# A change to a kernel

A Trainium2 kernel in raw Bass. Each change is traced through the code before it is run; then its result is given, and at the end why.

## The inputs

From the reference program:

~~~python
D_MODEL = 1024
BATCH = 1
SEQ = 512
DEPTH = 1
PLE_DIM = 256
NSA_HEADS = 8
NSA_KV_GROUPS = 2
NSA_REP = NSA_HEADS // NSA_KV_GROUPS
NSA_HEAD_DIM = 64
NSA_WIDTH = NSA_HEADS * NSA_HEAD_DIM
CMP_BLOCK = 32
CMP_STRIDE = 16
SEL_BLOCK = 64
N_SEL = 16
WINDOW = 512
SEL_Q_CHUNK = 16
MLA_HEADS = 8
Q_LORA = 256
KV_LORA = 128
QK_NOPE = 64
QK_ROPE = 32
V_DIM = 64
MLA_WIDTH = MLA_HEADS * V_DIM
ROPE_THETA = 10000.0
MAX_POS_OFFSET = 4096
D_FF = 2816
CONV_WIDTH = 3
Q_BLOCK = 128
EPS = 1e-6
NEG = -1e30
BIG = 1e9
IN_SIZES = (NSA_WIDTH, 6 * NSA_KV_GROUPS * NSA_HEAD_DIM, 3 * NSA_HEADS, Q_LORA, KV_LORA, QK_ROPE, 2 * D_MODEL)
N_IN = NSA_WIDTH + 6 * NSA_KV_GROUPS * NSA_HEAD_DIM + 3 * NSA_HEADS + Q_LORA + KV_LORA + QK_ROPE + 2 * D_MODEL
DEPTH_2 = 2
CHUNK = 64
N_A = DEPTH_2 // 2
N_B = DEPTH_2 - N_A
HGRN_EXPAND = 128
HGRN_HEADS = D_MODEL // 128
HGRN_FDIM = HGRN_HEADS * HGRN_EXPAND
HGRN_VDIM = D_MODEL // HGRN_HEADS
DIFF_HEADS = D_MODEL // 128
REL_BUCKETS = 32
def setup_inputs(seed=0):
    out = dict(first_inputs(seed))
    for name, value in second_inputs(seed + 1).items():
        if name != "x":
            out[name + "_2"] = value
    return out
def setup_inputs(seed=0):
    import zlib
    import numpy as np
    out = dict(_drawn_inputs(seed))
    spreads = {}
    factors = {'nsa_pos_k': 7.295,
     'nsa_ck_b1': 23.104,
     'nsa_cv_b1': 3.869,
     'mla_g_q': 3.298,
     'b_conv': 3.005,
     'b_norm_pre_2': 5.26,
     'b_norm_post_2': 2.934,
     'b_subln_2': 3.035}
    for name, (base, spread) in spreads.items():
        noise = np.random.default_rng([zlib.crc32(name.encode()), seed]).standard_normal(out[name].shape)
        drawn = base * np.exp(spread * noise) if base else spread * noise
        out[name] = jnp.asarray(drawn.astype(out[name].dtype))
    for name, factor in factors.items():
        out[name] = (out[name] * factor).astype(out[name].dtype)
    return out
~~~

## The kernel

This version passes the check below. Parts that the changes do not touch are left out, as marked.

~~~python
import math
from contextlib import ExitStack
import numpy as np
# ... lines 4 to 9 stand in the diff
ACT = mybir.ActivationFunctionType
AX_X = mybir.AxisListType.X
P = 128
T, D = 512, 1024
TT = T // P
KD = D // P
# ... lines 16 to 19 left out
CMP_L, CMP_S = 32, 16
# ... lines 21 to 24 left out
QK = NOPE + ROPE
O_KV = NH * DH
O_TOK = O_KV + 6 * G2 * DH
NTOK = 3 * NH + QL + KVL + ROPE
O_MERGE = O_TOK + NTOK
FF = 2816
NFF = FF // P
PLE = 256
THETA = 10000.0
HH = D // P
FF2 = 4 * D
NFF2 = FF2 // P
LEVELS = (1, 2, 4, 8, 16, 32, 64)
HW2 = T // 2
# ... lines 39 to 44 stand in the diff
TRI = 1280
STOP = None
def rel_segments():
    half = BUCKETS // 2
# ... lines 49 to 65 left out
    slots = []
# ... lines 67 to 102 left out
    for half in range(2):
# ... lines 104 to 132 left out
GROUPS = [("q", 4, "act"), ("kv01", 2, "act"), ("kv24", 2, "act"), ("kv35", 4, "vec"), ("tok", 8, "vec"),
# ... lines 134 to 136 left out
def group_table():
    at, by, out = 0, {"act": 0, "vec": 0, "conv": 0}, {}
    for name, n, reader in GROUPS:
        out[name] = (at, reader, by[reader])
        at += n
# ... lines 142 to 149 stand in the diff
    return u if u < U_DIFF else J_DIFF + (u - U_DIFF) // 2
def program(nc, t, out):
    with ExitStack() as ctx:
        ctx.enter_context(nc.allow_non_contiguous_dma(reason="a few hundred biases and positions, once"))
        def sb(name, shape, dt=F32):
            return ctx.enter_context(nc.sbuf_tensor(name, shape, dt))
        def sem(name):
# ... lines 157 to 167 stand in the diff
        small = sb("small", [P, 256])
        negh = sb("negh", [P, 8])
        lvmask = sb("lvmask", [P, len(LEVELS), HW2], U8)
        idmask = sb("idmask", [P, T], U8)
        def big(a, n):
            return BIG[:, a:a + n]
# ... lines 174 to 182 left out
        tok = big(14624, TT * NTOK).rearrange("p (t c) -> p t c", t=TT)
# ... lines 184 to 194 left out
        uT = BIG[:, :].rearrange("p (f t) -> p f t", t=T)
# ... lines 196 to 199 left out
        hQ, hF, hK = (big(4096 * i, 4096).rearrange("p (h t) -> p h t", h=HH) for i in range(3))
# ... lines 201 to 206 left out
        qp, ks = PB[:, 3584:4096], PB[:, 4096:4608]
        kst = PB[:, 4608:4608 + 384].rearrange("p (c k) -> p c k", c=3)
# ... lines 209 to 215 stand in the diff
        rbt = PB[0:2 * HH, 4480:4480 + BUCKETS]
        lamt = PB[:, 4608:4864].rearrange("p (a d) -> p a d", a=4)
        stage = PB[:, 0:5 * P].rearrange("p (a c) -> p a c", a=5)
# ... lines 219 to 225 stand in the diff
        pmin, psum_, prec = (small[:, a:a + 12].rearrange("p (b q) -> p b q", b=3) for a in (40, 52, 64))
        oss, orr = (small[:, a:a + 8].rearrange("p (b q) -> p b q", b=2) for a in (76, 84))
# ... lines 228 to 239 left out
        C_GAIN = {"mix": 0, "ffn": 8, "hgrn": 16, "mlp0": 24, "kv": 32, "dq": 40, "mlp1": 48}
        C_GQ, C_GKV, C_BCONV = 56, 58, 59
        NROW = 2 * FF // P
        C_CONV = C_BCONV + NROW
        CUT = 3 * NROW // 2
# ... lines 245 to 251 left out
        ring_full = [sem(f"ring_full{i}") for i in range(RING)]
        ring_used = sem("ring_used")
        consts = sem("consts")
        pool_chain, vec_chain, act_chain = sem("pool_chain"), sem("vec_chain"), sem("act_chain")
        cols_psum, cols_ready = sem("cols_psum"), sem("cols_ready")
        ss_ready, rstd_ready, xn_ready = sem("ss_ready"), sem("rstd_ready"), sem("xn_ready")
        tp_full, ht_act, ht_vec = sem("tp_full"), sem("ht_act"), sem("ht_vec")
# ... lines 259 to 264 stand in the diff
        trig_arg, trig_ready, gates_ready = sem("trig_arg"), sem("trig_ready"), sem("gates_ready")
        hid_psum, hid_ready, kvc_psum, kvc_ready = (sem(s) for s in ("hid_psum", "hid_ready", "kvc_psum", "kvc_ready"))
        cs_psum, cs_shift, cs_exp, cs_prob, pc_psum, pc_ready = (sem(s) for s in (
            "cs_psum", "cs_shift", "cs_exp", "cs_prob", "pc_psum", "pc_ready"))
        s_full, p_biased, p_exp, p_scaled = (sem(s) for s in ("s_full", "p_biased", "p_exp", "p_scaled"))
        pt_psum, pt_act, pt_vec, pv_done, o_evac = (sem(s) for s in ("pt_psum", "pt_act", "pt_vec", "pv_done", "o_evac"))
        mq_psum, mq_copied, mk_copied, mtok_done = (sem(s) for s in ("mq_psum", "mq_copied", "mk_copied", "mtok_done"))
        mt_psum, mt_evac = sem("mt_psum"), sem("mt_evac")
        conv_act, conv_vec, gelu_ready, u_ready = (sem(s) for s in ("conv_act", "conv_vec", "gelu_ready", "u_ready"))
        ps_free["conv"] = conv_vec
        pt_in_psum, ple_pt, gate_psum, gate_ready, eg_ready = (sem(s) for s in (
            "pt_in_psum", "ple_pt", "gate_psum", "gate_ready", "eg_ready"))
        relu_ready = sem("relu_ready")
        lv_ready, lv_psum, lv_masked, hs_ready = (sem(s) for s in ("lv_ready", "lv_psum", "lv_masked", "hs_ready"))
        kst_psum, kst_ready, kvs_psum, state_ready = (sem(s) for s in ("kst_psum", "kst_ready", "kvs_psum", "state_ready"))
        ho_psum, ho_ss, ho_r, on_ready, ot_psum, ot_evac = (sem(s) for s in (
            "ho_psum", "ho_ss", "ho_r", "on_ready", "ot_psum", "ot_evac"))
        rel_out, rel_in, hgz = sem("rel_out"), sem("rel_in"), sem("hgz")
        vec_lam, act_lam, merged = sem("vec_lam"), sem("act_lam"), sem("merged")
# ... lines 284 to 293 stand in the diff
            def __call__(self, ins):
# ... lines 295 to 298 left out
        def stop_at(name):
# ... lines 300 to 317 stand in the diff
            elif name == "nsa_ck_w1":
                n_used += 1
# ... lines 320 to 322 left out
            elif name in ("w_uq", "w_ukv"):
                slot_free.append((mq_psum, TT))
            elif name == "ple":
# ... lines 326 to 342 stand in the diff
            sp.wait_ge(stored, 16)
        @block.gpsimd
        def _(pool):
# ... lines 346 to 484 left out
            norm(5)
# ... lines 486 to 491 stand in the diff
            resid(5)
            if stop_at("diff"):
# ... lines 494 to 497 left out
        def _(act):
# ... lines 499 to 508 left out
            for j in range(3):
                for lo, hi in ((j * NROW, min((j + 1) * NROW, CUT)), (max(j * NROW, CUT), (j + 1) * NROW)):
                    if lo >= hi:
                        continue
                    part, r0 = (1, lo) if lo < CUT else (2, lo - CUT)
                    src = t["w_conv"][0][j].rearrange("(r c) -> r c", c=P)[lo - j * NROW:hi - j * NROW, :]
                    act.dma_start(stage[r0:r0 + hi - lo, part, :], src).then_inc(rows_in, 16)
            for j, name in enumerate(("nsa_pos_k", "nsa_pos_v")):
                for g2 in range(G2):
# ... lines 518 to 523 stand in the diff
                kind = NORMS[n]
                if kind != "raw":
                    k = n if n < 2 else n - 1
                    for tt in range(TT):
# ... lines 528 to 533 left out
                        a.activation(XN[:, tt, :], X[:, tt, :], ACT.Square, scale=float(D) ** -0.5,
# ... lines 535 to 554 stand in the diff
                    act.wait_ge(*((eg_ready, 2 * (tt + 1)) if r == 2 else (y_full, 4 * r + tt + 1)))
# ... lines 556 to 593 left out
            def head_out(base, h):
# ... lines 595 to 601 left out
                for tt in range(TT):
                    if i or tt:
                        act.wait_ge(ho_ss, 4 * i + tt)
                    a.activation(junk[:, :], bank[6][:, tt * P:(tt + 1) * P],
                                 ACT.Square, scale=float(P) ** -0.5,
# ... lines 607 to 613 stand in the diff
            for i, dst in enumerate((kcT, vcT)):
                evac("kv01", i, dst).then_inc(ps_free["act"], 1)
            for i, dst in enumerate((ksT, kwT)):
                evac("kv24", i, dst).then_inc(ps_free["act"], 1)
# ... lines 618 to 620 left out
            a.activation(gates[:, :, :], tok[:, :, 0:3 * NH], ACT.Sigmoid).then_inc(gates_ready, 1)
# ... lines 622 to 670 left out
            for j in range(NFF):
                if j >= 2:
                    act.wait_ge(u_ready, j - 1)
                for s in range(2):
                    f = s * NFF + j
                    wait_group("up", 2 * j + s)
# ... lines 677 to 684 stand in the diff
            norm(2)
# ... lines 686 to 691 stand in the diff
                    a.activation(gate[:, tt, h * HALF:(h + 1) * HALF], bank[2 * tt + h][:, :],
                                 ACT.Sigmoid).then_inc(gate_ready, 1)
            resid(2)
            if stop_at("ple"):
                return
# ... lines 697 to 708 stand in the diff
                    act.wait_ge(kvs_psum, h)
# ... lines 710 to 715 stand in the diff
            def mlp(name, l):
                base = NFF2 * l
                for f in range(NFF2):
                    n = base + f
                    if n >= 2:
# ... lines 721 to 734 stand in the diff
            exp(U_DIFF)
            exp(U_DIFF + 1)
            for h in range(HH + 2):
# ... lines 738 to 743 left out
                if 1 <= h <= HH:
# ... lines 745 to 750 stand in the diff
            norm(6)
            mlp("up1", 1)
            resid(6)
        @block.vector
        def _(vec):
            chain = Chain(vec, vec_chain)
            v = nc.vector
            def norm(n):
                kind = NORMS[n]
                if kind != "raw":
                    k = n if n < 2 else n - 1
                    for tt in range(TT):
# ... lines 763 to 781 stand in the diff
                    vec.wait_ge(yr_ready, 4 * r + tt + 1)
                    for h in range(2):
# ... lines 784 to 786 left out
                        src = gate[:, tt, h * HALF:(h + 1) * HALF] if r == 2 else bank[2 * tt + h][:, :]
# ... lines 788 to 838 left out
                v.tensor_copy(vsw[:, tt, :, :].rearrange("p j c -> p (j c)"), b[:, 0:256]).then_inc(ps_free["vec"], 1)
# ... lines 840 to 843 left out
                v.tensor_copy(tok[:, tt, 256 * s:256 * s + n], b[:, 0:n]).then_inc(ps_free["vec"], 1)
# ... lines 845 to 962 left out
                    v.tensor_tensor(mergedT[:, f, :], b[:, :], gm[:, f, :], ALU.mult).then_inc(ps_free["vec"], 1)
                else:
                    tmp = mtmp2[:, f % 2, :]
                    v.tensor_tensor(tmp, b[:, :], gm[:, KD + f, :], ALU.mult).then_inc(ps_free["vec"], 1)
# ... lines 967 to 973 left out
            for j in range(NFF):
                for s in range(2):
# ... lines 976 to 979 left out
                    for tap, sh in ((1, 1), (0, 2)):
                        ins = v.scalar_tensor_tensor(out=y[:, sh:T], in0=b[:, 0:T - sh], scalar=tapcol(tap, f),
                                                     in1=y[:, sh:T], op0=ALU.mult, op1=ALU.add)
                        if tap:
                            chain(ins)
# ... lines 985 to 997 stand in the diff
                    sl = gate[:, tt, h * HALF:(h + 1) * HALF]
                    v.tensor_tensor(sl, bank[2 * tt + h][:, :], sl, ALU.mult).then_inc(eg_ready, 1)
            resid(2)
# ... lines 1001 to 1010 stand in the diff
                i = base + h
                on = on_d if base else on_h
# ... lines 1013 to 1026 left out
            for h in range(HH):
# ... lines 1028 to 1072 left out
                v.tensor_tensor(ks, hK[:, h, :], sfx, ALU.mult).then_inc(hs_ready, 1)
# ... lines 1074 to 1076 left out
                for c in range(1, 3):
                    vec.wait_ge(state_ready, 3 * h + c)
                    v.scalar_tensor_tensor(out=state[:, c, :], in0=state[:, c - 1, :],
# ... lines 1080 to 1085 stand in the diff
            def mlp(name, l):
                for f in range(NFF2):
                    n = NFF2 * l + f
# ... lines 1089 to 1102 stand in the diff
            for m in range(2 * HH):
                chain(v.memset(bias_master(m)[0:DH, T - DH:T], MASKED))
# ... lines 1105 to 1107 left out
            for h in range(HH + 1):
# ... lines 1109 to 1126 left out
                    turned(J_DIFF + h)
                if h + 1 < HH:
# ... lines 1129 to 1134 stand in the diff
            norm(6)
            mlp("up1", 1)
            resid(6)
        @block.tensor
        def _(pe):
# ... lines 1140 to 1147 stand in the diff
                    pe.wait_ge(ps_free[GT[name][1]], GT[name][2] + i - 3)
                elif i == 0:
                    for e in ("act", "vec"):
                        before = sum(c for nm, c, r in GROUPS if r == e and GT[nm][0] < n)
# ... lines 1152 to 1160 stand in the diff
                else:
# ... lines 1162 to 1174 stand in the diff
                        s = slot(name, i // 2)
                        w = s.rearrange("p (k c) -> p k c", k=KD)
                    b = group(name, i)
                    for k in range(KD):
                        lhs = w[:, k, (i % 2) * P:(i % 2 + 1) * P] if weights is None else weights(s, i, k)
                        ins = m.matmul(b[:, :], lhs, x[:, k, :], start=(k == 0), stop=(k == KD - 1))
                    ins.then_inc(ps_full, 1)
            def token_major(name, i, cols, x, si):
                s = slot(name, si)[:, 0:KD * cols].rearrange("p (k c) -> p k c", k=KD)
                for tt in range(TT):
                    b = group(name, i + tt)
                    for k in range(KD):
# ... lines 1187 to 1192 stand in the diff
                    for j in range(2):
                        k = 2 * i + j
                        for tt in range(TT):
                            for h in range(2):
                                ins = m.matmul(bank[2 * tt + h][:, :], x[:, k, tt * P:(tt + 1) * P],
                                               s[:, j * D + h * HALF:j * D + (h + 1) * HALF],
                                               start=(k == 0), stop=(k == nk - 1))
                            if k == nk - 1:
                                ins.then_inc(s_last, 1)
                    if i < nk // 2 - 1:
                        ins.then_inc(ring_used, 1)
# ... lines 1204 to 1369 left out
            for i in range(16):
# ... lines 1371 to 1379 left out
                ins.then_inc(ps_full, 1)
            pe.wait_ge(merged, KD)
            rows_out("w_o", KD, mergedT, y_full)
# ... lines 1383 to 1398 stand in the diff
            pe.wait_ge(p_in, 16)
            for k in range(2):
                for tt in range(TT):
# ... lines 1402 to 1408 stand in the diff
                for h in range(2):
# ... lines 1410 to 1412 left out
                ins.then_inc(y_full, 1)
            if stop_at("ple"):
                return
            def head_turn(base, h):
                pe.wait_ge(on_ready, base + h + 1)
                if base + h:
                    pe.wait_ge(ot_evac, base + h)
                for tt in range(TT):
# ... lines 1421 to 1432 stand in the diff
            for h in range(HH):
# ... lines 1434 to 1463 left out
                for c in range(TT):
# ... lines 1465 to 1467 left out
                    if c:
                        pe.wait_ge(state_ready, 3 * h + c)
                        ins = m.matmul(dst, qp[:, c * P:(c + 1) * P], state[:, c - 1, :], start=False, stop=True)
# ... lines 1471 to 1491 stand in the diff
                h, mm = divmod(i, 2)
# ... lines 1493 to 1496 left out
            for h in range(HH + 2):
# ... lines 1498 to 1512 left out
                    ins.then_inc(pv_done, 1)
# ... lines 1514 to 1520 stand in the diff
def build(nc, names, tensors, out):
# ... lines 1522 to 1528 left out
def kernel(**inputs):
# ... lines 1530 to 1533 left out
    for name in _INS:
        a = np.ascontiguousarray(inputs[name])
        arrays[f"in_{name}_dram"] = a
        args.append(nc.dram_tensor(f"in_{name}_dram", a.shape, mybir.dt.from_np(a.dtype), kind="ExternalInput").ap())
# ... lines 1538 to 1541 left out
~~~

## The check

Each version is built for the chip and then run in the instruction-level simulator with its race detector on. The run must end, and the outputs must be finite and agree with the reference within bounds. A version can fail by a data race, a semaphore race, a deadlock, NaN or inf, wrong values, a read of memory that it has not written, or a refusal by the build. The simulator fills memory that was never written with NaN and refuses most reads of bytes that still belong to an earlier tile.

## Change 1, to the kernel above

~~~diff
--- before.py
+++ after.py
@@ -4,6 +4,7 @@
 import concourse.bass as bass
 from concourse import mybir
 F32 = mybir.dt.float32
+F32R = mybir.dt.float32r
 I32 = mybir.dt.int32
 U8 = mybir.dt.uint8
 ALU = mybir.AluOpType
@@ -39,6 +40,7 @@
 BUCKETS, MAXDIST = 32, 128
 LAM_INIT = 0.8 - 0.6 * math.exp(-0.3 * 1)
 RING, SLOT = 5, 2048
+RAW, HL = 2, 3
 HALF = D // 2
 QOFF = {3: 0, 2: 512, 0: 896, 1: 1024}
 QORDER = (3, 2, 0, 1)
@@ -142,8 +144,11 @@
         by[reader] += n
     return out
 GT = group_table()
+NEXT = (None, "up", "ple_gate", "hq", "up0", "dk", "up1")
 NORMS = ("mix", "ffn", "raw", "hgrn", "mlp0", "kvq", "mlp1")
+ROWS = {"w_o": KD, "down": NFF, "ple_gate": KD, "h_out": KD, "down0": NFF2, "d_out": KD, "down1": NFF2}
 UNITS_NSA, UNITS_MLA, UNITS_DIFF = 2 * NH, MH, 2 * HH
+TOKEN_MAJOR = ("hi", "hg", "dv")
 J_MLA, J_DIFF = UNITS_NSA, UNITS_NSA + UNITS_MLA
 U_DIFF = J_DIFF
 def job_of(u):
@@ -157,11 +162,21 @@
             return ctx.enter_context(nc.semaphore(name))
         bank = [ctx.enter_context(nc.psum_tensor(f"bank{i}", [P, 512], F32)) for i in range(8)]
         X = sb("X", [P, TT, D])
-        HT = sb("HT", [P, KD, T])
-        ring = sb("ring", [P, RING, SLOT])
         BIG = sb("BIG", [P, 8 * 2048])
-        GM = sb("GM", [P, 8192])
-        PB = sb("PB", [P, 5 * TRI])
+        with ExitStack() as first:
+            def sb1(name, shape):
+                return first.enter_context(nc.sbuf_tensor(name, shape, F32))
+            HT = sb1("HT", [P, KD, T])
+            GM = sb1("GM", [P, 8192])
+            PB = sb1("PB", [P, 5 * TRI])
+            ring = sb1("ring", [P, RING, SLOT])
+        HXh = sb("HXh", [P, KD, T], F32R)
+        HX2h = sb("HX2h", [P, KD, T], F32R)
+        HXl = sb("HXl", [P, KD, T], F32R)
+        HX2l = sb("HX2l", [P, KD, T], F32R)
+        sb("pb_rest", [P, 5 * TRI - KD * T])
+        raw = sb("raw", [P, RAW, SLOT])
+        WHL = sb("WHL", [P, HL, 2, D], F32R)
         GB = sb("GB", [P, D])
         ident = sb("ident", [P, P])
         cols = sb("cols", [P, 300])
@@ -209,7 +224,6 @@
         state = PB[:, 4992:4992 + 384].rearrange("p (c k) -> p c k", c=3)
         dK, dQ = (big(4096 * i, 4096).rearrange("p (h t) -> p h t", h=HH) for i in range(2))
         dV = big(8192, 4096).rearrange("p (t d) -> p t d", t=TT)
-        HT2 = GM[:, 0:4096].rearrange("p (k t) -> p k t", k=KD)
         on_h, on_d = (x.rearrange("p (b t c) -> p b t c", b=2, t=TT) for x in (PB[:, 5376:6400], GM[:, 0:1024]))
         subg = sb("subg", [P, 2, P])
         vec16 = PB[0:2 * HH, 3 * TRI:3 * TRI + 640]
@@ -219,7 +233,7 @@
         junk = sb("junk", [P, P])
         rel_dram = nc.dram_tensor("rel_dram", [2 * HH, P, 641], F32)
         def bias_master(m):
-            return GM[:, 4096 + 512 * m:4608 + 512 * m] if m < 8 else big(12288 + 512 * (m - 8), 512)
+            return GM[:, 512 * m:512 * (m + 1)] if m >= 8 else big(12288 + 512 * m, 512)
         ss, rstd = small[:, 0:4], small[:, 4:8]
         yss, yms, yr = small[:, 8:16], small[:, 16:20], small[:, 20:24]
         mss, mr = small[:, 24:32], small[:, 32:40]
@@ -259,6 +273,8 @@
         y_full, yss_ready, yr_ready = sem("y_full"), sem("yss_ready"), sem("yr_ready")
         t_full, x_ready, gain_in = sem("t_full"), sem("x_ready"), sem("gain_in")
         ps_full = sem("ps_full")
+        w_hi, w_lo, x_hi, x_lo = sem("w_hi"), sem("w_lo"), sem("x_hi"), sem("x_lo")
+        dq_hi, dq_lo = sem("dq_hi"), sem("dq_lo")
         ps_free = {"act": sem("ps_free_act"), "vec": sem("ps_free_vec")}
         mss_ready, mr_ready, mtok_ready = sem("mss_ready"), sem("mr_ready"), sem("mtok_ready")
         mct_psum, mct_ready = sem("mct_psum"), sem("mct_ready")
@@ -284,10 +300,23 @@
         stored = sem("stored")
         slots = weight_slots(t)
         slot_at = {(name, i): n for n, (name, i, _) in enumerate(slots)}
-        full_after, added = [], [0] * RING
+        n0 = slot_at["up", 0]
+        def place(n):
+            return n % RING if n < n0 else (n - n0) % RAW
+        full_after, added, before, held = [], [0] * RING, [], {}
         for n, (_, _, parts) in enumerate(slots):
-            added[n % RING] += 16 * len(parts)
-            full_after.append(added[n % RING])
+            added[place(n)] += 16 * len(parts)
+            full_after.append(added[place(n)])
+            before.append(held.get(place(n)))
+            held[place(n)] = n
+            if n == n0 - 1:
+                under = [held[RAW + i] for i in range(HL)]
+        units, unit_at = [], {}
+        for n, (name, i, _) in enumerate(slots):
+            if n >= n0 and name != "ple":
+                for j in range(2):
+                    unit_at[name, 2 * i + j] = len(units)
+                    units.append((n, j))
         class Chain:
             def __init__(self, eng, s):
                 self.eng, self.s, self.n = eng, s, 0
@@ -300,18 +329,30 @@
             return STOP == name
         def ycount(r, tt):
             return 8 * r + 2 * tt - (tt if r == 2 else 4 if r > 2 else 0)
-        slot_free, n_used = [], 0
+        slot_free, unit_free, n_used = [], [], 0
         outs = {"w_o": (y_full, 4), "down": (y_full, 8), "ple_gate": (gate_psum, 4), "h_out": (y_full, 16),
                 "down0": (y_full, 20), "d_out": (y_full, 24), "down1": (y_full, 28)}
         for n, (name, i, _) in enumerate(slots):
             g0 = GT[name][0] if name in GT else None
-            if name in outs:
+            if n >= n0 and name != "ple":
+                for j in range(2):
+                    if name in outs and 2 * i + j == ROWS[name] - 1:
+                        unit_free.append(outs[name])
+                    elif name in outs or name in TOKEN_MAJOR and j == 0:
+                        n_used += 1
+                        unit_free.append((ring_used, n_used))
+                    elif name in TOKEN_MAJOR:
+                        unit_free.append((ps_full, g0 + 4 * (i + 1)))
+                    else:
+                        unit_free.append((ps_full, g0 + 2 * i + j + 1))
+                slot_free.append((w_lo, len(unit_free)))
+            elif name in outs:
                 if n + 1 < len(slots) and slots[n + 1][0] == name:
                     n_used += 1
                     slot_free.append((ring_used, n_used))
                 else:
                     slot_free.append(outs[name])
-            elif name in ("kv35", "tok", "hi", "hg", "dv"):
+            elif name in ("kv35", "tok"):
                 slot_free.append((ps_full, g0 + 4 * (i + 1)))
             elif name in ("br_nsa", "br_mla"):
                 slot_free.append((ps_full, GT["br"][0] + 8 * i + (8 if name == "br_mla" else 4)))
@@ -326,17 +367,31 @@
                 slot_free.append((y_full, 12))
             else:
                 slot_free.append((ps_full, g0 + 2 * (i + 1)))
+        last = len(slots) if STOP is None else slot_at[{"mix": "up", "ffn": "ple_gate", "ple": "hq", "hgrn": "up0", "diff": "up1"}[STOP], 0]
+        n_units = sum(1 for n, _ in units if n < last)
+        def raw_unit(w):
+            n, j = units[w]
+            s = raw[:, place(n), :]
+            if slots[n][0] in ROWS or slots[n][0] in TOKEN_MAJOR:
+                return s[:, j * D:(j + 1) * D], lambda part: WHL[:, w % HL, part, :]
+            return s.rearrange("p (k a c) -> p k a c", k=KD, a=2)[:, :, j, :], \
+                lambda part: WHL[:, w % HL, part, :].rearrange("p (k c) -> p k c", k=KD)
+        def ht0(n):
+            return 8 * n - 4
+        x0, nx = {}, 0
+        for name in ("down", "h_out", "down0", "d_out", "down1"):
+            x0[name] = nx
+            nx += ROWS[name]
         block = ctx.enter_context(nc.Block())
         @block.sync
         def _(sp):
             sp.dma_start(X[:, :, :], t["x"][0].rearrange("(t p) d -> p t d", p=P)).then_inc(x_in, 16)
-            last = len(slots) if STOP is None else slot_at[{"mix": "up", "ffn": "ple_gate", "ple": "hq", "hgrn": "up0", "diff": "up1"}[STOP], 0]
             for n, (name, i, parts) in enumerate(slots[:last]):
-                if n >= RING:
-                    sp.wait_ge(*slot_free[n - RING])
-                s = ring[:, n % RING, :]
+                if before[n] is not None:
+                    sp.wait_ge(*slot_free[before[n]])
+                s = ring[:, place(n), :] if n < n0 else raw[:, place(n), :]
                 for view, src in parts:
-                    sp.dma_start(view(s), src).then_inc(ring_full[n % RING], 16)
+                    sp.dma_start(view(s), src).then_inc(ring_full[place(n)], 16)
             nres = 7 if STOP is None else {"mix": 1, "ffn": 2, "ple": 3, "hgrn": 4, "diff": 6}[STOP]
             sp.wait_ge(x_ready, 4 * nres)
             sp.dma_start(out[0].rearrange("(t p) d -> p t d", p=P), X[:, :, :]).then_inc(stored, 16)
@@ -486,6 +541,8 @@
             pool.wait_ge(rel_out, 16)
             pool.wait_ge(tp_full, 8 * 6)
             for m in range(2 * HH):
+                if m == HH:
+                    pool.wait_ge(ps_full, GT["dv"][0] + 16)
                 src = bass.AP(rel_dram, m * P * 641 + P - 1, [[640, P], [1, T]])
                 pool.dma_start(bias_master(m), src).then_inc(rel_in, 16)
             head_stats(HH, HH)
@@ -518,6 +575,31 @@
                     act.dma_start(stage[0:CMP_L, 3 + j, g2 * DH:(g2 + 1) * DH], t[name][0]).then_inc(rows_in, 16)
             def copy(dst, src, **k):
                 return a.activation(dst, src, ACT.Copy, **k)
+            done = [0]
+            def split(w):
+                while done[0] <= min(w, n_units - 1):
+                    u = done[0]
+                    act.wait_ge(ring_full[place(units[u][0])], full_after[units[u][0]])
+                    act.wait_ge(*(unit_free[u - HL] if u >= HL else slot_free[under[u]]))
+                    src, dst = raw_unit(u)
+                    copy(dst(0), src).then_inc(w_hi, 1)
+                    done[0] += 1
+            def rows_split(name, x, ready):
+                nk, w = ROWS[name], unit_at[name, 0]
+                def high(k):
+                    act.wait_ge(*ready(k))
+                    if k >= KD:
+                        act.wait_ge(*unit_free[w + k - KD])
+                    copy(HXh[:, k % KD, :], x[:, k, :]).then_inc(x_hi, 1)
+                for k in range(4):
+                    high(k)
+                    if k == 1:
+                        split(w + 2)
+                for k in range(nk):
+                    if k + 4 < nk:
+                        high(k + 4)
+                    if k < nk - 1:
+                        split(w + k + HL)
             def wait_group(name, i):
                 act.wait_ge(ps_full, GT[name][0] + i + 1)
             def norm(n):
@@ -535,20 +617,24 @@
                                      accum_out=ss[:, tt:tt + 1]).then_inc(ss_ready, 1)
                 if n == 0:
                     act.wait_ge(cols_ready, 1)
-                for kt in range(0, KD, 2):
+                    for kt in range(0, KD, 2):
+                        act.wait_ge(tp_full, kt + 1)
+                        c = C_GAIN[kind] + kt
+                        copy(HT[:, kt, :], bank[4 + kt % 4][:, :], scale=cols[:, c:c + 1]).then_inc(ht_act, 1)
+                    return
+                split(unit_at[NEXT[n], 0] + 1)
+                for kt in range(KD):
                     act.wait_ge(tp_full, 8 * n + kt + 1)
                     src = bank[4 + kt % 4][:, :]
                     if kind == "raw":
-                        copy(HT[:, kt, :], src).then_inc(ht_act, 1)
-                    elif kind == "kvq":
-                        copy(HT[:, kt, :], src, scale=cols[:, C_GAIN["kv"] + kt:C_GAIN["kv"] + kt + 1]) \
-                            .then_inc(act_chain, 1)
-                        chain.n += 1
-                        copy(HT2[:, kt, :], src, scale=cols[:, C_GAIN["dq"] + kt:C_GAIN["dq"] + kt + 1]) \
-                            .then_inc(ht_act, 1)
-                    else:
-                        c = C_GAIN[kind] + kt
-                        copy(HT[:, kt, :], src, scale=cols[:, c:c + 1]).then_inc(ht_act, 1)
+                        copy(HXh[:, kt, :], src).then_inc(ht_act, 1)
+                        continue
+                    c = C_GAIN["kv" if kind == "kvq" else kind] + kt
+                    copy(HXh[:, kt, :], src, scale=cols[:, c:c + 1]).then_inc(ht_act, 1)
+                    if kind == "kvq":
+                        c = C_GAIN["dq"] + kt
+                        copy(HX2h[:, kt, :], src, scale=cols[:, c:c + 1]).then_inc(dq_hi, 1)
+                split(unit_at[NEXT[n], 0] + 2)
             def resid(r):
                 for tt in range(TT):
                     n = ycount(r, tt)
@@ -607,7 +693,7 @@
                                  accum_out=oss[:, i % 2, tt:tt + 1]).then_inc(ho_ss, 1)
             def head_evac(base, h):
                 act.wait_ge(ot_psum, base + h + 1)
-                copy(HT[:, h, :], bank[7][:, :]).then_inc(ot_evac, 1)
+                copy((dQ if base else hQ)[:, h, :], bank[7][:, :]).then_inc(ot_evac, 1)
             norm(0)
             for r in range(R4):
                 evac("q", r, qT[:, r, :], scale=-(DH ** -0.5)).then_inc(ps_free["act"], 1)
@@ -677,8 +763,11 @@
                     a.activation(cv[:, j % 2, s, :], bank[(GT["up"][0] + 2 * j + s) % 4][:, :], ACT.Identity,
                                  bias=cols[:, C_BCONV + f:C_BCONV + f + 1],
                                  scale=tapcol(2, f)).then_inc(conv_act, 1)
+                    if f < 2 * NFF - 1:
+                        split(unit_at["up", 2 * j + s] + HL)
                 act.wait_ge(conv_vec, 2 * j + 1)
                 a.activation(cv[:, j % 2, 2, :], cv[:, j % 2, 0, :], ACT.Gelu_apprx_tanh).then_inc(gelu_ready, 1)
+            rows_split("down", uT, lambda k: (u_ready, k + 1))
             resid(1)
             if stop_at("ffn"):
                 return
@@ -686,6 +775,8 @@
             for k in range(2):
                 act.wait_ge(pt_in_psum, k + 1)
                 copy(pT[:, k, :], bank[k][:, :]).then_inc(ple_pt, 1)
+            for k in range(KD - 1):
+                split(unit_at["ple_gate", k] + HL)
             for tt in range(TT):
                 act.wait_ge(gate_psum, tt + 1)
                 for h in range(2):
@@ -697,12 +788,20 @@
             norm(3)
             for h in range(HH):
                 evac("hq", h, hQ[:, h, :], ACT.Silu).then_inc(ps_free["act"], 1)
+                split(unit_at["hq", h] + HL)
             for h in range(HH):
                 chain(evac("hf", h, hF[:, h, :], ACT.Sigmoid))
                 evac("hf", h, hK[:, h, :], ACT.Sigmoid, scale=-1.0).then_inc(ps_free["act"], 1)
+                split(unit_at["hf", h] + HL)
+            for i in range(8):
+                split(unit_at["hi", i] + HL)
             for i in range(16):
                 s, tt = divmod(i, TT)
+                if tt == 0:
+                    split(unit_at["hg", 2 * s] + HL)
                 evac("hg", i, hG[:, tt, 256 * s:256 * (s + 1)], ACT.Silu).then_inc(ps_free["act"], 1)
+                if tt == TT - 1:
+                    split(unit_at["hg", 2 * s + 1] + HL)
             for h in range(HH):
                 act.wait_ge(kst_psum, h + 1)
                 if h:
@@ -710,6 +809,7 @@
                 copy(kst[:, :, :].rearrange("p c k -> p (c k)"), bank[4][:, 0:384]).then_inc(kst_ready, 1)
                 head_out(0, h)
                 head_evac(0, h)
+            rows_split("h_out", hQ, lambda k: (ot_evac, k + 1))
             resid(3)
             if stop_at("hgrn"):
                 return
@@ -721,14 +821,21 @@
                         act.wait_ge(u_ready, NFF + n - 1)
                     evac(name, f, PB[:, 3072 + 512 * (n % 2):3584 + 512 * (n % 2)], ACT.Relu) \
                         .then_inc(ps_free["act"], 1)
+                    if f < NFF2 - 1:
+                        split(unit_at[name, f] + HL)
+                rows_split(f"down{l}", uT, lambda k: (u_ready, NFF + NFF2 * l + k + 1))
             norm(4)
             mlp("up0", 0)
             resid(4)
             norm(5)
             for h in range(HH):
                 evac("dk", h, dK[:, h, :]).then_inc(ps_free["act"], 1)
+                split(unit_at["dk", h] + HL)
+            for i in range(8):
+                split(unit_at["dv", i] + HL)
             for h in range(HH):
                 evac("dq", h, dQ[:, h, :], scale=-(DH ** -0.5)).then_inc(ps_free["act"], 1)
+                split(unit_at["dq", h] + HL)
             act.wait_ge(lam_in, 32)
             act.wait_ge(vec_lam, 1)
             a.activation(lam[:, 2:4], lam[:, 0:2], ACT.Exp).then_inc(act_lam, 1)
@@ -745,6 +852,7 @@
                     head_out(HH, h - 1)
                 if h >= 2:
                     head_evac(HH, h - 2)
+            rows_split("d_out", dQ, lambda k: (ot_evac, HH + k + 1))
             resid(5)
             if stop_at("diff"):
                 return
@@ -763,19 +871,54 @@
                         vec.wait_ge(rstd_ready, 4 * k + tt + 1)
                         v.tensor_scalar(XN[:, tt, :], X[:, tt, :], rstd[:, tt:tt + 1], None,
                                         ALU.mult).then_inc(xn_ready, 1)
-                for kt in range(1, KD, 2):
-                    vec.wait_ge(tp_full, 8 * n + kt + 1)
+                if n == 0:
+                    for kt in range(1, KD, 2):
+                        vec.wait_ge(tp_full, kt + 1)
+                        c = C_GAIN[kind] + kt
+                        v.tensor_scalar(HT[:, kt, :], bank[4 + kt % 4][:, :], cols[:, c:c + 1], None,
+                                        ALU.mult).then_inc(ht_vec, 1)
+                    return
+                split(unit_at[NEXT[n], 0] + 1)
+                for kt in range(KD):
+                    vec.wait_ge(ht_act, ht0(n) + kt + 1)
                     src = bank[4 + kt % 4][:, :]
+                    high = HXh[:, kt, :].bitcast(F32)
                     if kind == "raw":
-                        v.tensor_copy(HT[:, kt, :], src).then_inc(ht_vec, 1)
-                    elif kind == "kvq":
-                        c = C_GAIN["kv"] + kt
-                        chain(v.tensor_scalar(HT[:, kt, :], src, cols[:, c:c + 1], None, ALU.mult))
+                        v.tensor_tensor(HXl[:, kt, :], src, high, ALU.subtract).then_inc(ht_vec, 1)
+                        continue
+                    c = C_GAIN["kv" if kind == "kvq" else kind] + kt
+                    v.scalar_tensor_tensor(out=HXl[:, kt, :], in0=src, scalar=cols[:, c:c + 1], in1=high,
+                                           op0=ALU.mult, op1=ALU.subtract).then_inc(ht_vec, 1)
+                    if kind == "kvq":
+                        vec.wait_ge(dq_hi, kt + 1)
                         c = C_GAIN["dq"] + kt
-                        v.tensor_scalar(HT2[:, kt, :], src, cols[:, c:c + 1], None, ALU.mult).then_inc(ht_vec, 1)
-                    else:
-                        c = C_GAIN[kind] + kt
-                        v.tensor_scalar(HT[:, kt, :], src, cols[:, c:c + 1], None, ALU.mult).then_inc(ht_vec, 1)
+                        v.scalar_tensor_tensor(out=HX2l[:, kt, :], in0=src, scalar=cols[:, c:c + 1],
+                                               in1=HX2h[:, kt, :].bitcast(F32), op0=ALU.mult,
+                                               op1=ALU.subtract).then_inc(dq_lo, 1)
+                split(unit_at[NEXT[n], 0] + 2)
+            done = [0]
+            def split(w):
+                while done[0] <= min(w, n_units - 1):
+                    u = done[0]
+                    vec.wait_ge(w_hi, u + 1)
+                    src, dst = raw_unit(u)
+                    v.tensor_tensor(dst(1), src, dst(0).bitcast(F32), ALU.subtract).then_inc(w_lo, 1)
+                    done[0] += 1
+            def rows_split(name, x):
+                nk, w = ROWS[name], unit_at[name, 0]
+                def low(k):
+                    vec.wait_ge(x_hi, x0[name] + k + 1)
+                    v.tensor_tensor(HXl[:, k % KD, :], x[:, k, :], HXh[:, k % KD, :].bitcast(F32),
+                                    ALU.subtract).then_inc(x_lo, 1)
+                for k in range(4):
+                    low(k)
+                    if k == 1:
+                        split(w + 2)
+                for k in range(nk):
+                    if k + 4 < nk:
+                        low(k + 4)
+                    if k < nk - 1:
+                        split(w + k + HL)
             def resid(r):
                 vec.wait_ge(gain_in, 16 * (r + 1))
                 for tt in range(TT):
@@ -985,13 +1128,18 @@
                             chain.settle()
                         else:
                             ins.then_inc(conv_vec, 1)
+                    if f < 2 * NFF - 1:
+                        split(unit_at["up", 2 * j + s] + HL)
                 vec.wait_ge(conv_vec, 2 * j + 2)
                 vec.wait_ge(gelu_ready, j + 1)
                 v.tensor_tensor(uT[:, j, :], cv[:, j % 2, 2, :], cv[:, j % 2, 1, :], ALU.mult).then_inc(u_ready, 1)
+            rows_split("down", uT)
             resid(1)
             if stop_at("ffn"):
                 return
             norm(2)
+            for k in range(KD - 1):
+                split(unit_at["ple_gate", k] + HL)
             for tt in range(TT):
                 vec.wait_ge(y_full, 8 + tt + 1)
                 for h in range(2):
@@ -1001,10 +1149,19 @@
             if stop_at("ple"):
                 return
             norm(3)
+            for name in ("hq", "hf"):
+                for h in range(HH):
+                    split(unit_at[name, h] + HL)
             for i in range(16):
                 s, tt = divmod(i, TT)
+                if tt == 0:
+                    split(unit_at["hi", 2 * s] + HL)
                 b = wait_group("hi", i)
                 v.tensor_copy(hI[:, tt, 256 * s:256 * (s + 1)], b[:, 0:256]).then_inc(ps_free["vec"], 1)
+                if tt == TT - 1:
+                    split(unit_at["hi", 2 * s + 1] + HL)
+            for i in range(8):
+                split(unit_at["hg", i] + HL)
             vec.wait_ge(hgz, 1)
             chain(v.memset(klv[:, :, :], 0.0))
             def gated(base, h, gain, g):
@@ -1080,6 +1237,7 @@
                                            scalar=pfx[:, c * P + P - 1:c * P + P], in1=bank[5][:, c * P:(c + 1) * P],
                                            op0=ALU.mult, op1=ALU.add).then_inc(state_ready, 1)
                 gated(0, h, subg[:, 0, :], hG[:, :, h * P:(h + 1) * P])
+            rows_split("h_out", hQ)
             resid(3)
             if stop_at("hgrn"):
                 return
@@ -1089,14 +1247,25 @@
                     vec.wait_ge(ps_free["act"], GT[name][2] + f + 1)
                     r = PB[:, 3072 + 512 * (n % 2):3584 + 512 * (n % 2)]
                     v.tensor_tensor(uT[:, f, :], r, r, ALU.mult).then_inc(u_ready, 1)
+                    if f < NFF2 - 1:
+                        split(unit_at[name, f] + HL)
+                rows_split(f"down{l}", uT)
             norm(4)
             mlp("up0", 0)
             resid(4)
             norm(5)
+            for h in range(HH):
+                split(unit_at["dk", h] + HL)
             for i in range(16):
                 s, tt = divmod(i, TT)
+                if tt == 0:
+                    split(unit_at["dv", 2 * s] + HL)
                 b = wait_group("dv", i)
                 v.tensor_copy(dV[:, tt, 256 * s:256 * (s + 1)], b[:, 0:256]).then_inc(ps_free["vec"], 1)
+                if tt == TT - 1:
+                    split(unit_at["dv", 2 * s + 1] + HL)
+            for h in range(HH):
+                split(unit_at["dq", h] + HL)
             vec.wait_ge(act_lam, 1)
             chain(v.tensor_scalar(lam[:, 4:5], lam[:, 3:4], lam[:, 2:3], -LAM_INIT, ALU.subtract, ALU.add))
             vec.wait_ge(rel_in, 16 * 2 * HH)
@@ -1129,6 +1298,7 @@
                     biased(u + 3, bias_master(2 * h + 3))
                 if h:
                     gated(HH, h - 1, subg[:, 1, :], None)
+            rows_split("d_out", dQ)
             resid(5)
             if stop_at("diff"):
                 return
@@ -1140,8 +1310,12 @@
             m = nc.tensor
             def slot(name, i=0):
                 n = slot_at[name, i]
-                pe.wait_ge(ring_full[n % RING], full_after[n])
-                return ring[:, n % RING, :]
+                pe.wait_ge(ring_full[place(n)], full_after[n])
+                return ring[:, place(n), :] if n < n0 else raw[:, place(n), :]
+            def unit(name, i):
+                w = unit_at[name, i]
+                pe.wait_ge(w_lo, w + 1)
+                return WHL[:, w % HL, 0, :], WHL[:, w % HL, 1, :]
             def group(name, i):
                 n = GT[name][0] + i
                 if i >= 4:
@@ -1152,9 +1326,11 @@
                         if before:
                             pe.wait_ge(ps_free[e], before)
                 return bank[n % 4]
-            def ht_ready(n):
-                pe.wait_ge(ht_act, 4 * (n + 1))
-                pe.wait_ge(ht_vec, 4 * (n + 1))
+            def x_wait(n, k):
+                if n == 5.5:
+                    pe.wait_ge(dq_lo, k + 1)
+                elif n is not None:
+                    pe.wait_ge(ht_vec, ht0(n) + k + 1)
             def norm(n):
                 if NORMS[n] == "raw":
                     pe.wait_ge(x_ready, 4 * n)
@@ -1162,13 +1338,17 @@
                     pe.wait_ge(xn_ready, 4 * ((n if n < 2 else n - 1) + 1))
                 src = X if NORMS[n] == "raw" else XN
                 for kt in range(KD):
-                    if kt >= 4:
-                        pe.wait_ge((ht_act, ht_vec)[kt % 2], 4 * n + (kt - 4) // 2 + 1)
+                    if kt >= 4 and n == 0:
+                        pe.wait_ge((ht_act, ht_vec)[kt % 2], (kt - 4) // 2 + 1)
+                    elif kt >= 4:
+                        x_wait(5.5 if n == 5 else n, kt - 4)
                     for tt in range(TT):
                         ins = m.transpose(bank[4 + kt % 4][:, tt * P:(tt + 1) * P], src[:, tt, kt * P:(kt + 1) * P],
                                           ident[:, :])
                     ins.then_inc(tp_full, 1)
-                ht_ready(n)
+                if n == 0:
+                    pe.wait_ge(ht_act, 4)
+                    pe.wait_ge(ht_vec, 4)
             def feature_major(name, n, x, weights=None):
                 for i in range(n):
                     if i % 2 == 0:
@@ -1187,6 +1367,51 @@
                         ins = m.matmul(b[:, 0:cols], x[:, k, tt * P:(tt + 1) * P], s[:, k, :], start=(k == 0),
                                        stop=(k == KD - 1))
                     ins.then_inc(ps_full, 1)
+            def split_features(name, n, norm=None, x=(HXh, HXl)):
+                for i in range(n):
+                    wh, wl = (w.rearrange("p (k c) -> p k c", k=KD) for w in unit(name, i))
+                    b = group(name, i)
+                    for k in range(KD):
+                        if i == 0:
+                            x_wait(norm, k)
+                        m.matmul(b[:, :], wh[:, k, :], x[0][:, k, :], start=(k == 0), stop=False)
+                        m.matmul(b[:, :], wh[:, k, :], x[1][:, k, :], start=False, stop=False)
+                        ins = m.matmul(b[:, :], wl[:, k, :], x[0][:, k, :], start=False, stop=(k == KD - 1))
+                    ins.then_inc(ps_full, 1)
+            def split_tokens(name):
+                for s in range(D // 256):
+                    for half in range(2):
+                        wh, wl = (w.rearrange("p (k c) -> p k c", k=KD // 2) for w in unit(name, 2 * s + half))
+                        for tt in range(TT):
+                            b = group(name, 4 * s + tt) if half == 0 else bank[(GT[name][0] + 4 * s + tt) % 4]
+                            for k in range(KD // 2):
+                                xh, xl = (x[:, half * KD // 2 + k, tt * P:(tt + 1) * P] for x in (HXh, HXl))
+                                first, end = half + k == 0, half == 1 and k == KD // 2 - 1
+                                m.matmul(b[:, 0:256], xh, wh[:, k, :], start=first, stop=False)
+                                m.matmul(b[:, 0:256], xh, wl[:, k, :], start=False, stop=False)
+                                ins = m.matmul(b[:, 0:256], xl, wh[:, k, :], start=False, stop=end)
+                            if half == 1:
+                                ins.then_inc(ps_full, 1)
+                            elif tt == TT - 1:
+                                ins.then_inc(ring_used, 1)
+            def split_rows(name, s_last, norm=None):
+                nk = ROWS[name]
+                for k in range(nk):
+                    wh, wl = unit(name, k)
+                    if norm is None:
+                        pe.wait_ge(x_lo, x0[name] + k + 1)
+                    else:
+                        x_wait(norm, k)
+                    for tt in range(TT):
+                        xh, xl = (x[:, k % KD, tt * P:(tt + 1) * P] for x in (HXh, HXl))
+                        for i, (x, w) in enumerate(((xh, wh), (xh, wl), (xl, wh))):
+                            for h in range(2):
+                                ins = m.matmul(bank[2 * tt + h][:, :], x, w[:, h * HALF:(h + 1) * HALF],
+                                               start=(k == 0 and i == 0), stop=(k == nk - 1 and i == 2))
+                        if k == nk - 1:
+                            ins.then_inc(s_last, 1)
+                    if k < nk - 1:
+                        ins.then_inc(ring_used, 1)
             def rows_out(name, nk, x, s_last):
                 for i in range(nk // 2):
                     s = slot(name, i)
@@ -1383,16 +1608,10 @@
             if stop_at("mix"):
                 return
             norm(1)
-            for j in range(NFF):
-                w = slot("up", j).rearrange("p (k a c) -> p k a c", k=KD, a=2)
-                for i in (2 * j, 2 * j + 1):
-                    b = group("up", i)
-                    for k in range(KD):
-                        ins = m.matmul(b[:, :], w[:, k, i % 2, :], HT[:, k, :], start=(k == 0), stop=(k == KD - 1))
-                    ins.then_inc(ps_full, 1)
+            split_features("up", 2 * NFF, 1)
             pe.wait_ge(conv_vec, 2 * NFF)
             pe.wait_ge(u_ready, NFF)
-            rows_out("down", NFF, uT, y_full)
+            split_rows("down", y_full)
             if stop_at("ffn"):
                 return
             norm(2)
@@ -1402,7 +1621,7 @@
                     ins = m.transpose(bank[k][:, tt * P:(tt + 1) * P], ptok[:, tt, k * P:(k + 1) * P], ident[:, :])
                 ins.then_inc(pt_in_psum, 1)
             pe.wait_ge(ple_pt, 2)
-            rows_out("ple_gate", KD, HT, gate_psum)
+            split_rows("ple_gate", gate_psum, 2)
             s = slot("ple")
             for tt in range(TT):
                 pe.wait_ge(gate_ready, 2 * (tt + 1))
@@ -1421,12 +1640,10 @@
                     ins = m.transpose(bank[7][:, tt * P:(tt + 1) * P], (on_d if base else on_h)[:, h % 2, tt, :], ident[:, :])
                 ins.then_inc(ot_psum, 1)
             norm(3)
-            feature_major("hq", 8, HT)
-            feature_major("hf", 8, HT)
-            for i in range(4):
-                token_major("hi", 4 * i, 256, HT, i)
-            for i in range(4):
-                token_major("hg", 4 * i, 256, HT, i)
+            split_features("hq", 8, 3)
+            split_features("hf", 8)
+            split_tokens("hi")
+            split_tokens("hg")
             pe.wait_ge(ps_free["act"], GT["hg"][2] + 16)
             pe.wait_ge(ps_free["vec"], GT["hi"][2] + 16)
             NL = len(LEVELS)
@@ -1471,21 +1688,20 @@
                 ins.then_inc(ho_psum, 1)
                 head_turn(0, h)
             pe.wait_ge(ot_evac, HH)
-            rows_out("h_out", KD, HT, y_full)
+            split_rows("h_out", y_full)
             if stop_at("hgrn"):
                 return
             def mlp(l):
                 norm(4 + 2 * l)
-                feature_major(f"up{l}", NFF2, HT)
+                split_features(f"up{l}", NFF2, 4 + 2 * l)
                 pe.wait_ge(ps_free["act"], GT[f"up{l}"][2] + NFF2)
                 pe.wait_ge(u_ready, NFF + NFF2 * (l + 1))
-                rows_out(f"down{l}", NFF2, uT, y_full)
+                split_rows(f"down{l}", y_full)
             mlp(0)
             norm(5)
-            feature_major("dk", 8, HT)
-            for i in range(4):
-                token_major("dv", 4 * i, 256, HT, i)
-            feature_major("dq", 8, HT2)
+            split_features("dk", 8, 5)
+            split_tokens("dv")
+            split_features("dq", 8, 5.5, (HX2h, HX2l))
             pe.wait_ge(ps_free["act"], GT["dq"][2] + 8)
             pe.wait_ge(ps_free["vec"], GT["dv"][2] + 16)
             def diff_scores(i):
@@ -1514,7 +1730,7 @@
                 if h >= 2:
                     head_turn(HH, h - 2)
             pe.wait_ge(ot_evac, 2 * HH)
-            rows_out("d_out", KD, HT, y_full)
+            split_rows("d_out", y_full)
             if stop_at("diff"):
                 return
             mlp(1)
~~~

### Trace

1. Inventory, in diff order.
 - Constants: `F32R`, `RAW, HL = 2, 3`, `NEXT`, `ROWS`, `TOKEN_MAJOR`.
 - Buffers: `HT`, `GM`, `PB`, `ring` go into a scope that ends; `HXh`, `HX2h`, `HXl`, `HX2l`, `raw`, `WHL` follow. `HT2` goes; `bias_master` halves swap.
 - Semaphores: `w_hi`, `w_lo`, `x_hi`, `x_lo`, `dq_hi`, `dq_lo`. Bookkeeping: `place`, `before`, `under`, `units`, `unit_free`.
 - Sync: DMA waits use `before[n]`. Pool: a `dv` wait before master 8.
 - ACT and vector: `split`, `rows_split`, a new `norm`, split calls in every phase; `head_evac` writes `hQ`/`dQ`.
 - Tensor: `unit`, `x_wait`, `split_features`, `split_tokens`, `split_rows`; `ht_ready` remains only for norm 0.

2. Overlay, in fp32 words per partition, if the freed scope's space is reused in order. `HT` 4096 is followed by `GM` 8192, `PB` 6400 and `ring` 10240. `HXh` covers `HT`; `HX2h` covers `GM[0:4096]`; `HXl` covers `GM[4096:8192]`; `HX2l` covers `PB[0:4096]`; `pb_rest` is 6400-4096=2304. `raw` is 4096 words, ring slots 0 and 1. `WHL` is 3*2*1024=6144, slots 2 to 4. Total growth is zero.

3. Does the first write of `WHL` meet an old ring slot? `under = [held[RAW + i] ...]` names the last occupants of slots 2, 3, 4, and `act.wait_ge(... slot_free[under[u]])` waits for each. `raw` places 0 and 1 use `before[n]`. That ordering holds.

4. Unit counts. A feature slot yields units 2i and 2i+1, freed at `g0 + 2 * i + j + 1`, matching one `ps_full` per group. For `hi`, the j=0 unit is freed by `ring_used` after tt=3, and j=1 by `ps_full` g0+4(i+1). For `down`, units 0 to 20 raise `ring_used`, and 21 uses y_full 8. The tensor code raises each in that order.

5. Can the weight pipeline stall? `split(w + k + HL)` reuses unit w+k, whose matmuls need x part k; `high(k + 4)` has already been issued. For `down` k=0, four parts and three units are ready. At k=20 the split reaches w+23, the next phase's second unit, and waits only for unit w+20. In `hi`, s=1: vector calls `split(hi+5)` before evacuating group 4, waiting for half 0 of s=1. That half needs groups 0 to 3 freed, which vector did earlier. The `ple` slot blocks only `hq` slot 1; unit hq+2 is requested in norm 3, after y_full 12. No cycle appears.

6. Semaphore offsets in norm. Norm 0 raises `ht_act` and `ht_vec` by 4, later norms by 8. `ht0(n)` is 8n-4: norm 1 starts at 4, norm 2 at 12, norm 6 at 44. These agree.

7. Does `rows_split` overwrite operands still in use? Before `down`, ACT has waited for all 44 `up` groups, so `HXh` is no longer read; vector writes `HXl` after `x_hi`. Before `h_out`, ACT has passed `ot_psum` 8, and `head_evac` writes `hQ[:, h, :]` only after that head. Part k≥8 waits `unit_free[w+k-8]`. These close. Masters 8 to 15 lie on `HXl`; the pool waits for the last `dv` group, closing that.

8. In `kvq`, ACT raises `ht_act` after the `HXh` copy, then copies the same bank to `HX2h`, while vector may already read that bank. Could this be a bank conflict? The Trainium skill's PSUM page counts read against read on one bank and quadrant as a collision, and nothing printed orders the two. Whether the detector reports two reads is unclear, so this remains a possible fault.

9. Where did the removed `ht_ready(n)` matter? It held the tensor engine until both readers had emptied banks 4 to 7. After norms 1, 3, 4, 5, 6 comes `split_features`, which uses `bank[n % 4]`, banks 0 to 3, so it does not touch them. The later row products there follow much longer waits.

10. Norm 2 is followed by `split_rows("ple_gate", gate_psum, 2)`, which writes `bank[2 * tt + h]`, that is banks 0 to 7. At k=0 its waits are `unit`, `w_lo` for ple_gate unit 0, and `x_wait(2, 0)`, `ht_vec` ≥ 12+1 = 13. That certifies only vector's kt=0 subtraction. With start=True, tt=2 writes banks 4 and 5, and tt=3 banks 6 and 7.

11. What do these banks still hold? Transposes kt=4..7 lie in banks 4..7, and vector must read them in `v.tensor_tensor(HXl[:, kt, :], src, high, ALU.subtract)`, raising `ht_vec` to 17..20. During the transposes the tensor engine waited, at kt=7, for vector kt=3, or `ht_vec` 16. Thus none of the four last vector reads is certified.

12. Does something between close it? `pe.wait_ge(ple_pt, 2)`: ACT raises `ple_pt` after its own norm 2 loop, so ACT's reads of banks 4 to 7 are finished. ACT does not wait for vector there. Its `split(unit_at["ple_gate", 0] + 2)` waits for `ring_full` and for `down`'s y_full 8. That raw slot's refill depends on `w_lo` of `down` units, raised before norm 2's subtractions. The other `w_lo` wait, for unit 0, is met by vector's `split(... + 1)`, which stands before its kt loop. `p_in` is only a DMA count. No chain leads from vector's kt=4..7 reads to the k=0 writes.

13. Usual timing may leave vector ahead, as ACT copies a weight unit and two `pT` tiles first. That is only timing: vector waits for `ht_act` 20 and can run last. The accesses are a tensor write and a vector read in the same bank, which the skill's PSUM page says must be guarded by semaphore.

14. Weighing. Allocation, unit counts and slot waits close. The unordered pair at `ple_gate` k=0 exists on every schedule and comes before the `kvq` double read. It replaces the complete wait formerly made by `ht_ready(2)`. The forecast is a data race report on PSUM banks 4 to 7. Some doubt remains over a detector that sees only accesses overlapping in time.

Verdict before the run: it fails with a data race (chance of passing: 17 in 100).

### Result

The version failed with a data race.

~~~text
PsumBankConflict: PSUM bank conflict (core 0): PE WRITE(bank4) and the earlier DVE READ(bank4) both use PSUM bank 4, partitions 0-31, and nothing orders them: the earlier instruction is DVE instruction #765 and engine PE is only synchronized with DVE instructions through #764.
Prior Instruction I-5275 : DVE TensorTensor wait:S[ht_act]>=17 out=[dt.float32r@HXl_set+2048:[[4096, 128], [1, 512]]] in=[dt.float32@bank4_set:[[512, 128], [1, 512]], dt.float32@HXh_set+2048:[[4096, 128], [1, 512]]] op=AluOpType.subtract  update:S[ht_vec]++1
Current Instruction I-10881 :  PE Matmult out=[dt.float32@bank4_set:[[512, 128], [1, 512]]] in=[dt.float32r@WHL_set:[[6144, 128], [1, 512]], dt.float32r@HXh_set+256:[[4096, 128], [1, 128]]] start_tensor_calc=True stop_tensor_calc=False tile_size=(128, 128) tile_position=(0, 0) 
~~~

## Trying a fix

Steps 10 to 12 found it: `ht_act` ≥ 17 is norm 2, kt=4, against the `ple_gate` start on bank4. Tensor must wait for `ht_vec` 20 before `split_rows`. Step 8's `kvq` double read lacks order too; waiting for `dq_hi` before vector's first read mends it.

~~~diff
--- before.py
+++ after.py
@@ -882,4 +882,6 @@
                 for kt in range(KD):
                     vec.wait_ge(ht_act, ht0(n) + kt + 1)
+                    if kind == "kvq":
+                        vec.wait_ge(dq_hi, kt + 1)
                     src = bank[4 + kt % 4][:, :]
                     high = HXh[:, kt, :].bitcast(F32)
@@ -891,5 +893,4 @@
                                            op0=ALU.mult, op1=ALU.subtract).then_inc(ht_vec, 1)
                     if kind == "kvq":
-                        vec.wait_ge(dq_hi, kt + 1)
                         c = C_GAIN["dq"] + kt
                         v.scalar_tensor_tensor(out=HX2l[:, kt, :], in0=src, scalar=cols[:, c:c + 1],
@@ -1622,4 +1623,5 @@
                 ins.then_inc(pt_in_psum, 1)
             pe.wait_ge(ple_pt, 2)
+            x_wait(2, KD - 1)
             split_rows("ple_gate", gate_psum, 2)
             s = slot("ple")
~~~

`x_wait(2, KD - 1)` asks for 12+7+1 = 20, so all four last vector reads precede the writes to banks 4 to 7. Vector reaches 20 without `ple_gate` output, and ACT raises `dq_hi` without waiting for vector on that tile, so neither wait closes a cycle. No count or buffer changes. The remaining risk is a second fault in the overlays whose placements are left out, or in the later row phases; a pass is more likely than not. Chance of passing: 66 in 100.

The patched version passed the check.

The run confirms that the patched version passes; it was not run on a chip. The patch cures the fault. "Tensor must wait for `ht_vec` 20 before `split_rows`" is too strict: the tt=2 products are the first to write banks 4 to 7, so a wait there would do. The patch gives up the part-by-part start of `ple_gate`, and in `kvq` the overlap of vector's first read with ACT's second. No run tested the `kvq` hunk alone.

## Why change 1 failed

The deciding rule, in the message and on the Trainium skill's PSUM page, is that accesses by different engines to one bank and quadrant must be ordered. Before the change, `ht_ready(n)` at the end of norm protected these banks; the change kept full waits there only for n == 0. By the PSUM page, a chip that overlaps the two accesses raises `PSUM_COLLISION`, and the colliding reads mostly return wrong data; a late vector read would also take the matmul's data.

The trace in hindsight. The forecast before the first run was right, and steps 10 to 12 decided it.

Step 1 is false in "`ht_ready` remains only for norm 0": the diff deletes that function, and norm 0 has two direct waits of 4 instead. Its "split calls in every phase" is too wide as well: the diff adds none before norm 1.

Step 12 names the wrong source for the `w_lo` of `ple_gate` unit 0. Vector's `rows_split("down", uT)` has already split units 0 and 1 of `ple_gate`, as the arithmetic of step 5 gives, so `split(... + 1)` in norm 2 finds nothing left to do. That `w_lo` comes even earlier, and the conclusion stands.

The result settles step 14's doubt about the checker for a tensor write after a vector read.

Step 8's double read in `kvq` is absent from the patched version, where `vec.wait_ge(dq_hi, kt + 1)` precedes vector's first read of the bank. Whether the checker would have reported two reads was not run.

To carry over. When one complete wait becomes per-part waits, check what else it protected: here, follow each source PSUM bank to its next writer and confirm that a wait before that write covers the last reader.
